# A change to a kernel

A Trainium2 kernel in raw Bass. Each change is traced through the code before it is run; then its result is given, and at the end why.

## The inputs

From the reference program:

~~~python
D_MODEL = 1024
BATCH = 1
SEQ = 512
DEPTH = 1
MIX_WIDTH = D_MODEL
SGU_WIDTH = MIX_WIDTH // 2
SGU_HEADS = 4
SGU_HEAD_DIM = SGU_WIDTH // SGU_HEADS
SGU_CHUNK = 128
RET_WIDTH = MIX_WIDTH - SGU_WIDTH
RET_HEADS = 4
RET_HEAD_DIM = RET_WIDTH // RET_HEADS
RET_CHUNK = 128
ROPE_BASE = 10000.0
IN_WIDTH = 2 * SGU_WIDTH + 4 * RET_WIDTH
IN_SPLITS = (SGU_WIDTH, 2 * SGU_WIDTH, 2 * SGU_WIDTH + RET_WIDTH,
             2 * SGU_WIDTH + 2 * RET_WIDTH, 2 * SGU_WIDTH + 3 * RET_WIDTH)
PEER_HEADS = 8
PEER_N_KEYS = 128
PEER_N_EXPERTS = PEER_N_KEYS * PEER_N_KEYS
PEER_TOPK = 16
PEER_QUERY_DIM = 256
PEER_KEY_DIM = PEER_QUERY_DIM // 2
PEER_TOKEN_BLOCK = 128
LN_EPS = 1e-5
GN_EPS = 1e-5
DEEPNORM_ALPHA = (2.0 * DEPTH) ** 0.25
DEEPNORM_BETA = (8.0 * DEPTH) ** -0.25
kernel_name = "hybrid_sgu_retention_peer_deepnorm"
_drawn_inputs = setup_inputs
def setup_inputs(seed: int = 0) -> dict:
    key = jax.random.key(seed)
    ks = jax.random.split(key, 20)
    f32 = jnp.float32
    nrm = lambda k, shape, scale: jax.random.normal(k, shape, f32) * scale
    base_decay = jnp.asarray(np.log(2.0 ** (5.0 + np.arange(RET_HEADS)) - 1.0), f32)
    return {
        "x": jax.random.normal(ks[0], (BATCH, SEQ, D_MODEL), f32),
        "w_in": nrm(ks[1], (DEPTH, D_MODEL, IN_WIDTH), D_MODEL ** -0.5),
        "sgu_ln_w": 1.0 + nrm(ks[2], (DEPTH, SGU_WIDTH), 0.02),
        "sgu_ln_b": nrm(ks[3], (DEPTH, SGU_WIDTH), 0.02),
        "sgu_w_s": nrm(ks[4], (DEPTH, SGU_HEADS, SGU_CHUNK, SGU_CHUNK), SGU_CHUNK ** -0.5),
        "sgu_b": 1.0 + nrm(ks[5], (DEPTH, SGU_HEADS, SGU_CHUNK), 0.02),
        "ret_decay_fwd": base_decay[None] + nrm(ks[6], (DEPTH, RET_HEADS), 0.05),
        "ret_decay_bwd": base_decay[None] + nrm(ks[7], (DEPTH, RET_HEADS), 0.05),
        "ret_gn_w": 1.0 + nrm(ks[8], (DEPTH, RET_WIDTH), 0.02),
        "w_out": nrm(ks[9], (DEPTH, MIX_WIDTH, D_MODEL), DEEPNORM_BETA * MIX_WIDTH ** -0.5),
        "ln1_w": 1.0 + nrm(ks[10], (DEPTH, D_MODEL), 0.02),
        "ln1_b": nrm(ks[11], (DEPTH, D_MODEL), 0.02),
        "peer_w_q": nrm(ks[12], (DEPTH, D_MODEL, PEER_HEADS * PEER_QUERY_DIM), D_MODEL ** -0.5),
        "peer_sub_keys": nrm(ks[13], (DEPTH, PEER_HEADS, 2, PEER_N_KEYS, PEER_KEY_DIM), PEER_KEY_DIM ** -0.5),
        "peer_u": nrm(ks[14], (DEPTH, PEER_N_EXPERTS, D_MODEL), D_MODEL ** -0.5),
        "peer_v": nrm(ks[15], (DEPTH, PEER_N_EXPERTS, D_MODEL), DEEPNORM_BETA),
        "ln2_w": 1.0 + nrm(ks[16], (DEPTH, D_MODEL), 0.02),
        "ln2_b": nrm(ks[17], (DEPTH, D_MODEL), 0.02),
    }
def setup_inputs(seed=0):
    import zlib
    import numpy as np
    out = dict(_drawn_inputs(seed))
    spreads = {}
    factors = {'sgu_ln_w': 3.209,
     'sgu_ln_b': 3.275,
     'sgu_b': 3.139,
     'ret_gn_w': 3.358,
     'ln2_w': 2.855,
     'ln2_b': 2.874}
    for name, (base, spread) in spreads.items():
        noise = np.random.default_rng([zlib.crc32(name.encode()), seed]).standard_normal(out[name].shape)
        drawn = base * np.exp(spread * noise) if base else spread * noise
        out[name] = __import__('jax').numpy.asarray(drawn.astype(out[name].dtype))
    for name, factor in factors.items():
        out[name] = (out[name] * factor).astype(out[name].dtype)
    return out
~~~

## The kernel

This version passes the check below. Parts that the changes do not touch are left out, as marked.

~~~python
import numpy as np
import concourse.bass as bass
from concourse import mybir
from contextlib import ExitStack
P = 128
SEQ, D = 512, 1024
NT = SEQ // P
KC = D // P
GW = 512
HEADS = 4
PH, TOPK, NK = 8, 16, 128
RING = 6
TILE0 = 4
ZSTAT_ROW = 272
GATHERED = 2
GUNITS = GATHERED * PH
DENSE = (NT - GATHERED) * P
HALF = NK // 2
DPAIRS = 4
FILL = list(range(16, HALF)) + list(range(16))
ROWS = GUNITS * TOPK
GROUPS = DENSE // 8
LAG = 2 * TOPK
EARLY = 4
EARLY_STEP = 16 * EARLY // GROUPS
LATE = HALF // 2 - EARLY
ROUND_ROW = 84
FIRST_ROWS = 9
CHOICES_ROW = 24
LATER_CHOICES = {ROUND_ROW + 1: 7, ROUND_ROW + 6: 8, ROUND_ROW + 12: 9, ROUND_ROW + 18: 10, ROUND_ROW + 24: 11, ROUND_ROW + 90: 12}
QUARTER = HALF // 2
TEAMS = DENSE // 16
SPREAD = ((1, 0), (1, 1))
def team_rows(r, s):
    first = {(0, 1): ROUND_ROW + 1, (1, 0): ROUND_ROW + 31, (1, 1): ROUND_ROW + 61}[r, s]
    return [first + m * 15 // 8 for m in range(TEAMS)]
def teams_after(n):
    return [(r, s, m) for r, s in SPREAD for m, row in enumerate(team_rows(r, s)) if row == n]
def products_after(n):
    return [k for k in range(HALF // 2) if n == team_rows(1, 1)[0] + (k + 2) * 15 // 8]
def sequence(r, n):
    if n < HALF:
        return n if r == 0 else HALF + n - 2 * LATE if n >= 2 * LATE else 2 * HALF + 2 * EARLY + n
    return 2 * HALF * r + n + (2 * EARLY if r == 0 else 0)
SEQUENCE = sorted((sequence(r, n), r, n) for r in range(2) for n in range(0, 2 * HALF, 2))
def chosen_before(n):
    units = [LATER_CHOICES[n]] if n in LATER_CHOICES else []
    if n % TOPK == 2 and n // TOPK + 2 < GUNITS and n // TOPK + 2 not in LATER_CHOICES.values():
        units.append(n // TOPK + 2)
    if n >= CHOICES_ROW and (n - CHOICES_ROW) % 2 == 0 and (n - CHOICES_ROW) // 2 < DENSE // P * PH:
        units.append(GUNITS + (n - CHOICES_ROW) // 2)
    return units
BATCH = 4
WIDE = 4
PAIRS = WIDE * TOPK + (TOPK - WIDE) * WIDE
HEAD_ORDER = list(range(TILE0, PH)) + list(range(TILE0))
ALPHA = 2.0 ** 0.25
EPS = 1e-5
SCALE = float(P) ** -0.5
STRIP = 2 * SEQ - P
NEG = -3.0e38
PIECES = 2
GATE_SCALE = 2.0 ** 14
GV, GU, GQ, GK, GRV, GG = range(6)
GROUP_COL = {GV: 512, GU: 0, GQ: 1024, GK: 1536, GRV: 2048, GG: 2560}
WRING = 4
WPART = 4
def static_jobs():
    jobs = []
    def add(kind, *arg, by):
        jobs.append((kind, arg, by))
    def split(g, *parts):
        for c in parts:
            jobs.append(("split", (g, c), None))
    def transposed(t):
        add("xT", t, 0, by="dve")
        add("xT", t, 1, by="dve")
# ... lines 78 to 109 left out
    def score(h):
        for m in range(NT):
            add("score", h, m, by="dve")
# ... lines 113 to 169 left out
    def gate_round():
        waiting = []
        for n in range(GROUPS):
            jobs.append(("half", (n,), None))
            while waiting and waiting[0] <= EARLY_STEP * (n - 1):
                add("act", 1, LATE + waiting.pop(0) // 16 - 1, by="dve")
            add("gate", n, by="dve")
            jobs.append(("early", (n,), None))
            if EARLY_STEP * (n + 1) // 16 > EARLY_STEP * n // 16:
                waiting.append(EARLY_STEP * (n + 1) // 16 * 16)
        for done in waiting:
            add("act", 1, LATE + done // 16 - 1, by="dve")
# ... lines 182 to 202 left out
    for i, (kind, arg, by) in enumerate(jobs):
# ... lines 204 to 220 left out
        elif kind == "act" and arg[0] == 1 and arg[1] >= LATE:
            b = 6 + arg[1] % 2
        elif scoring and not late:
            b = n_score % 4
            n_score += 1
# ... lines 226 to 231 left out
def layer(nc, x, w_in, sgu_ln_w, sgu_ln_b, sgu_w_s, sgu_b, decay_fwd, decay_bwd, gn_w, w_out, ln1_w, ln1_b,
# ... lines 233 to 238 left out
    ALU, ACT = mybir.AluOpType, mybir.ActivationFunctionType
    AX = mybir.AxisListType
    JOBS, USED, FRONT = static_jobs()
    BANK = {(kind,) + arg: (b, n) for kind, arg, _, b, n in JOBS}
    TEAM = [("team",) + rs + (m,) for rs in SPREAD for m in range(TEAMS)]
    TEAM0 = {rs: k * TEAMS for k, rs in enumerate(SPREAD)}
    ctx = ExitStack()
    with ctx:
        def sb(name, shape, dt=f32):
            return ctx.enter_context(nc.sbuf_tensor(name, shape, dt))
        def sem(name):
            return ctx.enter_context(nc.semaphore(name))
        def parts(name, shape):
            with nc.sbuf_tensor(name, shape, f32r) as view:
                return view
# ... lines 254 to 256 left out
        rows = big[:, :].rearrange("p (s n) -> p s n", n=D)
        urow = [rows[:, s, :] for s in range(RING)]
        vrow = [rows[:, 8 + s, :] for s in range(RING)]
        xlo = parts("x_lo", [P, NT * D])[:, :].rearrange("p (t k n) -> p t k n", t=NT, k=KC)
        xh = sb("xh", [P, NT * D])
        xhi = parts("x_hi", [P, KC * SEQ])[:, :].rearrange("p (k n) -> p k n", k=KC)
        xT = sb("xT", [P, KC, SEQ])
        def w_lo(g):
            return wparts[:, 2 * (g % 2), :, :]
        def w_hi(g):
            return wparts[:, 2 * (g % 2) + 1, :, :]
        def w_full(g):
            return wring[:, 2 * (g % 2), :, :]
# ... lines 270 to 274 left out
        S = pool_mem[:, 0:8192]
# ... lines 276 to 279 left out
        X = pool_mem[:, 4096:20480].rearrange("p (i n) -> p i n", i=HALF)
# ... lines 281 to 292 left out
        ahead, behind = (mix1[:, 2048 + 1024 * i:2048 + 1024 * i + STRIP] for i in range(2))
        acc_rows = [y[:, t * D:(t + 1) * D] for t in range(GATHERED)]
        qh0 = y[:, 2 * D:2 * D + 512].rearrange("p (s q n) -> p s q n", s=2, q=2)
        qh = mix1[:, D:3 * D].rearrange("p (s q n) -> p s q n", s=2, q=2)
        qkT = qk1.rearrange("p (a h n) -> p a h n", a=2, h=HEADS)
        wq = qk1.rearrange("p (s k n) -> p s k n", s=2, k=KC)
        wr = sb("wr", [P, 1024])
        wsT = wr[:, 0:512].rearrange("p (h n) -> p h n", h=HEADS)
        ropet = wr[:, 512:1024].rearrange("p (t a n) -> p t a n", t=NT, a=2)
        xT1 = xT[:, :, :].rearrange("p k n -> p (k n)")
        hT = xT1.rearrange("p (a k n) -> p a k n", a=2, k=KC)
        dring = [y[:, 2048:4096], big[:, 6 * D:8 * D], big[:, 14 * D:16 * D], xT1[:, 0:2048]]
        ohj = wr[:, :].bitcast(f16).rearrange("p (b q n t) -> p b q n t", b=2, q=2, t=4)
        lookd = wr[:, :].bitcast(bf16)
        ohi = sb("ohi", [P, 2, 2, PIECES, HALF, 4], f16)
        grid = sb("grid", [P, NK, 4], f16)
        table = sb("table", [P, TOPK, TOPK], bf16)
        work = sb("work", [P, 512])
        lookg = work[:, 0:256].bitcast(bf16)
        ohi16 = ohi[:].rearrange("p b q c n t -> p b (q c n t)").rearrange(
            "p b (q c n t) -> p b q c n t", q=4, c=PIECES, t=4)
        alpha_ident = ohi[:].rearrange("p b q c n t -> p (b q c n t)")[:, 0:2 * P].bitcast(f32)
        eq16 = work[:, 0:256].bitcast(f16).rearrange("p (q n t) -> p q n t", q=4, t=4)
        eqi = [work[:, 256 * k:256 * k + 256].bitcast(f16).rearrange("p (q n t) -> p q n t", q=2, t=4)
               for k in range(2)]
        ident = sb("ident", [P, P])
        zstat = sb("zstat", [P, 5, 2])
        zsum, zmean, zvar, zscale, zshift = (zstat[:, k, :] for k in range(5))
        zsq = [pool_mem[:, 4096 + a * D:4096 + (a + 1) * D] for a in range(2)]
        iota = sb("iota", [P, NK])
        dec = sb("dec", [P, 10, 2 * HEADS])
        ln_cols = dec[:, 0:2, :]
        dense_sum, dense_sq = (dec[:, 2 + k, 0:4].rearrange("p (a c) -> p a c", a=2) for k in range(2))
        dense_part, dense_mean, dense_var, dense_r, dense_shift = (dec[:, 4 + k, 0:2] for k in range(5))
        st = sb("st", [P, 8, 6])
        mv = sb("mv", [P, 8, 2])
        nw = sb("nw", [P, 4, 8])
# ... lines 330 to 335 left out
        pick = sb("pick", [P, 2, TOPK])
        best = sb("best", [P, GUNITS, TOPK])
        idx = sb("idx", [P, GUNITS, TOPK], i32)
        negmax = sb("negmax", [P, GUNITS])
        esum = sb("esum", [P, GUNITS])
        rsum = sb("rsum", [P, GUNITS])
        dots = sb("dots", [P, 4, TOPK])
        wgt = sb("wgt", [P, 2, TOPK])
        sel = sb("sel", [P, 2, 2, PH, TOPK])
        ohl = sel[:].rearrange("p a b h k -> p (a b h k)").bitcast(f16).rearrange("p (q n t) -> p q n t", q=2, t=4)
        gated = sb("gated", [P, 2 * PH, TOPK])
        minus_key = gated[:].rearrange("p u k -> p (u k)")
        dsum = sb("dsum", [P, 2 * PH])
        selT = sb("selT", [P, 2, DENSE], f16)
        pieces = sb("pieces", [P, DENSE // 4, PIECES, 4], f16)
        gateT = [work[:, 256:512], work[:, 0:256]]
        early_acts = [xh[:, GATHERED * D + 512 * k:GATHERED * D + 512 * k + 512] for k in range(EARLY)]
        ps = ctx.enter_context(nc.psum_tensor("ps", [P, 8, 512], f32))
        acc = [ps[:, 2 * k:2 * k + 2, :].rearrange("p a n -> p (a n)") for k in range(2)]
        full = [sem(f"bank_full{b}") for b in range(8)]
        free = [sem(f"bank_free{b}") for b in range(8)]
        s_x = [sem(f"x_loaded{t}") for t in range(NT)]
        s_w = [[sem(f"weights_loaded{s}_{c}") for c in range(WPART)] for s in range(2)]
        s_whi, s_gvlo, s_wlo = sem("weights_hi_ready"), sem("weights_gv_lo_ready"), sem("weights_lo_ready")
        s_wo = [sem(f"w_out_loaded{s}") for s in range(2)]
        s_wdone = sem("weights_used")
        s_ws, s_keys, s_rope = sem("ws_loaded"), sem("keys_loaded"), sem("rope_loaded")
        s_gain, s_dec, s_ln = sem("gains_loaded"), sem("decay_loaded"), sem("ln_loaded")
        s_const = sem("constants_ready")
        s_xhi, s_xT = sem("xT_hi_ready"), sem("xT_ready")
        s_wsT, s_keysT = sem("wsT_ready"), sem("keysT_ready")
        s_gv, s_vln = sem("gelu_v_ready"), sem("vln_ready")
        s_gu, s_mix = sem("gelu_u_ready"), sem("gating_ready")
        s_adec, s_edec = sem("absdecay_ready"), sem("expdecay_ready")
# ... lines 370 to 373 left out
        s_norm = sem("normalised_ready")
        s_gg = sem("gate_times_gain_ready")
        s_prob, s_rn, s_rT = sem("prob_ready"), sem("retention_ready"), sem("retentionT_ready")
        s_lncol, s_hvar, s_hstat = sem("ln_columns_loaded"), sem("dense_h_variance_ready"), sem("dense_h_scale_ready")
        s_hz = sem("dense_h_normalised")
        s_h, s_hT, s_y = sem("h_ready"), sem("hT_ready"), sem("y_started")
        s_wq = [sem(f"wq_loaded{s}") for s in range(2)]
        s_wqd = sem("wq_used")
        s_qh, s_sc = sem("query_ready"), sem("key_scores_ready")
        s_qh0, s_sc0 = sem("query0_ready"), sem("key_scores0_ready")
        s_best, s_exp = sem("best_ready"), sem("exp_ready")
        s_idx = sem("indices_ready")
        s_u = [sem(f"urow_gathered{s}") for s in range(RING)]
        s_v = [sem(f"vrow_gathered{s}") for s in range(RING)]
        s_dot, s_gel, s_vadd = sem("dots_done"), sem("gelu_ready"), sem("vrows_added")
        s_blk = [sem(f"blocks_loaded{s}") for s in range(DPAIRS)]
        s_vblkd = sem("v_block_used")
        s_chosen, s_off, s_dexp = sem("dense_chosen"), sem("offsets_ready"), sem("dense_exp_ready")
        s_gates, s_selT = sem("gates_ready"), sem("selT_ready")
        s_oh, s_ohl = sem("onehots_ready"), sem("last_eight_onehots_ready")
        s_ohq = sem("last_four_onehots_ready")
        s_act, s_wgtd = sem("dense_gelu_ready"), sem("dense_weights_ready")
        s_gx, s_gl = sem("gate_matrix_ready"), sem("dense_gelu_in_psum")
        s_early, s_earlyd = sem("early_gelu_ready"), sem("early_products_ready")
        s_vdone = sem("experts_added")
        s_alpha, s_zvar, s_zstat = sem("alpha_identity_ready"), sem("dense_variance_ready"), sem("dense_scale_ready")
        s_zn, s_zout = sem("dense_normalised"), sem("dense_output_ready")
        s_ln2, s_out = sem("output_ready"), sem("output_stored")
        peer_u2, peer_v2 = peer_u[0], peer_v[0]
        w_in3 = w_in[0].rearrange("(k p) n -> p k n", p=P)
        w_out3 = w_out[0].rearrange("(k p) n -> p k n", p=P)
        w_q3 = w_q[0].rearrange("(k p) n -> p k n", p=P)
        out3 = out[0].rearrange("(t p) n -> p t n", p=P)
        def w_low(engine, g, c):
            ks = slice(c * KC // WPART, (c + 1) * KC // WPART)
            return engine.tensor_tensor(w_lo(g)[:, ks, :], w_full(g)[:, ks, :], w_hi(g)[:, ks, :].bitcast(f32),
                                        ALU.subtract)
        block = ctx.enter_context(nc.Block())
        @block.sync
        def _(sp):
            def load_group(g, parts=range(WPART)):
                if g >= 2:
                    sp.wait_ge(s_wdone, g - 1)
                c0, n = GROUP_COL[g], KC // WPART
                for c in parts:
                    sp.dma_start(w_full(g)[:, c * n:(c + 1) * n, :], w_in3[:, c * n:(c + 1) * n, c0:c0 + GW]
                                 ).then_inc(s_w[g % 2][c], 16)
            def load_x(t):
                sp.dma_start(xh[:, t * D:(t + 1) * D], x[0, t * P:(t + 1) * P, :]).then_inc(s_x[t], 16)
# ... lines 423 to 428 left out
            for t in range(2, NT):
                load_x(t)
            for i, row in enumerate((sgu_ln_w[0], sgu_ln_b[0], gn_w[0], sgu_b[0].rearrange("h l -> (h l)"))):
                sp.dma_start(gains[:, i, :], row.partition_broadcast(P)).then_inc(s_gain, 16)
            load_group(GU)
# ... lines 434 to 450 left out
            sp.wait_ge(s_scored, 1)
            for n, h in enumerate(list(range(TILE0)) + HEAD_ORDER):
                if n >= 2:
                    sp.wait_ge(s_wqd, n - 1)
# ... lines 455 to 489 left out
        def _(pool):
            nc.gpsimd.memset(ident[:], 0.0).then_inc(s_const, 1)
            nc.gpsimd.iota(iota[:], pattern=[[1, NK]], base=0, channel_multiplier=0,
                           allow_small_or_imprecise_dtypes=True).then_inc(s_const, 1)
            pool.wait_ge(s_const, 2)
            nc.gpsimd.affine_select(out=ident[:], in_=ident[:], compare_op=ALU.not_equal, fill=1.0, base=0,
                                    pattern=[[-1, P]], channel_multiplier=1).then_inc(s_const, 1)
            for g in range(GU, GG + 1):
                for c in range(WPART):
                    pool.wait_ge(s_whi, WPART * g + c + 1)
                    w_low(nc.gpsimd, g, c).then_inc(s_wlo, 1)
                if g == GK:
                    pool.wait_ge(s_mix, HEADS)
                    nc.gpsimd.iota(ahead, pattern=[[1, STRIP]], base=-(SEQ - P), channel_multiplier=-1,
                                   allow_small_or_imprecise_dtypes=True).then_inc(s_const, 1)
            pool.wait_ge(s_gain, 64)
            for t in range(NT):
                pool.wait_ge(s_gate, t + 1)
                nc.gpsimd.tensor_tensor(gate[:, t, :], gate[:, t, :], gains[:, 2, :], ALU.mult).then_inc(s_gg, 1)
            pool.wait_ge(s_gg, NT)
            for h in range(HEADS):
                pool.wait_ge(s_norm, h + 1)
                o = rnorm[:, h, :].rearrange("p (c n) -> p c n", c=NT)
                nc.gpsimd.tensor_tensor(o, o, gate[:, :, h * P:(h + 1) * P], ALU.mult).then_inc(s_rn, 1)
            pool.wait_ge(s_rT, HEADS)
            def gather_u(n):
                u, e = divmod(n, TOPK)
                if e == 0:
                    pool.wait_ge(s_idx, u + 1)
                if n >= RING:
                    pool.wait_ge(s_dot, n - RING + 1)
                nc.gpsimd.indirect_dma_start(urow[n % RING], None, peer_u2,
                                             bass.IndirectOffsetOnAxis(ap=idx[:, u, e:e + 1], axis=0)
                                             ).then_inc(s_u[n % RING], 16)
            def gather_v(n):
                u, e = divmod(n, TOPK)
                if n == 0:
                    pool.wait_ge(s_wdone, 8)
                if n >= RING:
                    pool.wait_ge(s_vadd, n - RING + 1)
                nc.gpsimd.indirect_dma_start(vrow[n % RING], None, peer_v2,
                                             bass.IndirectOffsetOnAxis(ap=idx[:, u, e:e + 1], axis=0)
                                             ).then_inc(s_v[n % RING], 16)
            for n in range(ROWS + LAG):
                if n < ROWS:
                    gather_u(n)
                if n >= LAG:
                    gather_v(n - LAG)
        @block.scalar
        def _(act):
            A = nc.scalar
            def copy(dst, src):
                return A.activation(dst, src, ACT.Copy)
            def exps(u):
                act.wait_ge(s_best, u + 1)
                A.activation(best[:, u, :], best[:, u, :], ACT.Exp, bias=negmax[:, u:u + 1],
                             accum_out=esum[:, u:u + 1]).then_inc(s_exp, 1)
            act.wait_ge(s_const, 3)
            A.activation(alpha_ident, ident[:], ACT.Copy, scale=ALPHA).then_inc(s_alpha, 1)
            A.activation(dots[:, 0, 0:1], ident[:, 0:1], ACT.Gelu)
            for kind, arg, by, b, n in JOBS:
                if kind == "scale":
                    t = arg[0]
                    act.wait_ge(s_h, 2 * t + 2)
                    A.activation(acc_rows[t], xh[:, t * D:(t + 1) * D], ACT.Copy, scale=ALPHA).then_inc(s_y, 1)
                    continue
                if kind in ("early", "expert"):
                    continue
                if kind == "dnorm":
                    a = arg[0] - GATHERED
                    act.wait_ge(s_hstat, a + 1)
                    for half in range(2):
                        z = xh[:, arg[0] * D + half * 512:arg[0] * D + half * 512 + 512]
                        A.activation(z, z, ACT.Identity, scale=dense_r[:, a:a + 1], bias=dense_shift[:, a:a + 1])
                        A.drain().then_inc(s_hz, 1)
                    continue
                if kind == "half":
# ... lines 567 to 574 left out
                    A.drain()
                    A.activation(four, four, ACT.Relu, bias=1.0, scale=-1.0).then_inc(s_ohq, 1)
                    continue
                if kind == "onehot":
# ... lines 579 to 582 left out
                    A.drain()
                    A.activation(ohl, ohl, ACT.Relu, bias=1.0, scale=-1.0)
                    A.drain().then_inc(s_ohl, 1)
                    continue
# ... lines 587 to 596 left out
                if kind == "split":
# ... lines 598 to 601 left out
                    continue
                if by != "act" and kind not in ("xT", "act"):
                    continue
                act.wait_ge(full[b], n + 1)
                bank = ps[:, b, :]
                bank4 = bank.rearrange("p (c n) -> p c n", c=4)
                if kind == "xT":
# ... lines 609 to 616 left out
                elif kind == "gu":
                    A.activation(mixT[:, arg[0], :], bank, ACT.Gelu).then_inc(free[b], 1)
                    A.drain().then_inc(s_gu, 1)
                    if arg[0] == 3:
                        act.wait_ge(s_adec, 1)
                        A.activation(dec[:, 3, :], dec[:, 2, :], ACT.Exp, scale=-1.0).then_inc(s_edec, 1)
                elif kind == "qkT":
                    w, t = arg
# ... lines 625 to 639 left out
                elif kind == "out":
                    t, half = arg
                    a = t - GATHERED
                    A.activation(xh[:, t * D + half * 512:t * D + half * 512 + 512], bank, ACT.Copy,
                                 accum_out=dense_sum[:, a, half:half + 1])
                    if half == 1:
                        A.drain()
                        A.activation(dense_part[:, a:a + 1], dense_sum[:, a, 0:1], ACT.Copy, scale=-1.0 / D)
                        A.drain()
                        A.activation(dense_mean[:, a:a + 1], dense_sum[:, a, 1:2], ACT.Identity, scale=-1.0 / D,
                                     bias=dense_part[:, a:a + 1])
                        A.drain()
                        for c in range(2):
                            b_, _ = BANK["out", t, c]
                            A.activation(ps[:, b_, :], ps[:, b_, :], ACT.Square, bias=dense_mean[:, a:a + 1],
                                         accum_out=dense_sq[:, a, c:c + 1]).then_inc(free[b_], 1)
                        A.drain().then_inc(s_hvar, 1)
                elif kind == "hT" and arg[0] >= GATHERED:
# ... lines 658 to 660 left out
                    for i in range(4):
                        k = 4 * half + i
                        last = A.activation(hT[:, 1, k, (t - GATHERED) * P:(t - GATHERED + 1) * P], bank4[:, i, :],
                                            ACT.Identity, scale=ln_cols[:, 0, k:k + 1], bias=ln_cols[:, 1, k:k + 1])
                    last.then_inc(free[b], 1)
                    A.drain().then_inc(s_hT, 1)
# ... lines 667 to 705 left out
                elif kind == "team":
                    _, s, m = arg
                    if m == 0:
                        act.wait_ge(s_vblkd, QUARTER * (s + 1))
                    A.activation(X[:, QUARTER * s:QUARTER * (s + 1), 16 * m:16 * m + 16],
                                 bank.rearrange("p (t i) -> p i t", t=16), ACT.Copy,
                                 scale=1.0 / GATE_SCALE).then_inc(free[b], 1)
                    if m == TEAMS - 1:
                        A.drain().then_inc(s_gx, 1)
                elif kind == "selT":
                    a = arg[0]
                    copy(selT[:, 0:2, a * P:(a + 1) * P], bank4[:, 0:2, :])
                    copy(gateT[0][:, a * P:(a + 1) * P], bank4[:, 2, :]).then_inc(free[b], 1)
                    A.drain().then_inc(s_selT, 1)
                    if a == 1:
                        A.activation(minus_key, selT[:, 1, :], ACT.Copy, scale=-1.0)
                        A.drain()
            act.wait_ge(s_vdone, 1)
            for a in range(2):
                z = xh[:, (GATHERED + a) * D:(GATHERED + a + 1) * D]
                A.activation(z, acc[a], ACT.Copy, accum_out=zsum[:, a:a + 1])
                A.drain()
                A.activation(zmean[:, a:a + 1], zsum[:, a:a + 1], ACT.Copy, scale=-1.0 / D)
                A.drain()
                A.activation(zsq[a], z, ACT.Square, bias=zmean[:, a:a + 1], accum_out=zvar[:, a:a + 1])
            A.drain().then_inc(s_zvar, 1)
            act.wait_ge(s_zstat, 1)
            for a in range(2):
                z = xh[:, (GATHERED + a) * D:(GATHERED + a + 1) * D]
                for c in (0, 512):
                    A.activation(z[:, c:c + 512], z[:, c:c + 512], ACT.Identity, scale=zscale[:, a:a + 1],
                                 bias=zshift[:, a:a + 1]).then_inc(s_zn, 1)
            for t in range(GATHERED):
                for half in range(2):
                    act.wait_ge(s_ln2, 2 * t + half + 1)
                    c = half * 512
                    act.dma_start(out3[:, t, c:c + 512], acc_rows[t][:, c:c + 512]).then_inc(s_out, 16)
        @block.vector
        def _(dve):
            V = nc.vector
            fence = V.drain
            def rstd(var, n, post=None):
                v, r, a = nw[:, 0, 0:n], nw[:, 3, 0:n], nw[:, 1, 0:n]
                if n == 1:
                    neg_half = st[:, 7, 0:1]
                half = nw[:, 2, 0:n].bitcast(i32)
                fence()
                V.tensor_scalar(v, var, EPS, None, ALU.add)
# ... lines 754 to 771 left out
            def layer_norm(z, w, b, done=None, known=0):
# ... lines 773 to 779 left out
                for i in range(n):
# ... lines 781 to 783 left out
                    last = V.scalar_tensor_tensor(z[:, c], z[:, c], r, b[:, c], ALU.mult, ALU.add)
                    if done is not None and i < n - 1:
                        last.then_inc(done, 1)
                return last
# ... lines 788 to 822 left out
            for kind, arg, by, b, n in JOBS[:FRONT]:
# ... lines 824 to 837 left out
                if kind == "norm":
# ... lines 839 to 841 left out
                    for g in (h - 1, h):
                        b_ = BANK["read", g][0]
                        for c in range(NT):
                            i = NT * (g % 2) + c
                            last = V.tensor_scalar(rnorm[:, g, c * P:(c + 1) * P], ps[:, b_, c * P:(c + 1) * P],
                                                   mv[:, i, 0:1], r[:, i:i + 1], ALU.subtract, ALU.mult)
                        last.then_inc(free[b_], 1)
# ... lines 849 to 909 left out
            def residual(t, half):
                b, n = BANK["out", t, half]
                if half == 0:
                    dve.wait_ge(s_x[t], 32)
                dve.wait_ge(full[b], n + 1)
                z = xh[:, t * D + half * 512:t * D + half * 512 + 512]
                V.scalar_tensor_tensor(z, z, ALPHA, ps[:, b, :], ALU.mult, ALU.add).then_inc(free[b], 1)
            def first_norm(t, known=0):
                fence()
                layer_norm(xh[:, t * D:(t + 1) * D], lnp[:, 0, :], lnp[:, 1, :], s_h, known).then_inc(s_h, 1)
            def dense_norm(t):
                a = t - GATHERED
                var = dense_var[:, a:a + 1]
                dve.wait_ge(s_hvar, a + 1)
                V.tensor_tensor(var, dense_sq[:, a, 0:1], dense_sq[:, a, 1:2], ALU.add)
                fence()
                V.tensor_scalar(var, var, 1.0 / D, None, ALU.mult)
                r = rstd(var, 1)
                V.tensor_copy(dense_r[:, a:a + 1], r)
                V.tensor_tensor(dense_shift[:, a:a + 1], dense_mean[:, a:a + 1], r, ALU.mult)
                fence().then_inc(s_hstat, 1)
            def top16(src, values, index, spare):
                V.max(values[:, 0:8], src)
                fence()
                V.max_index(index[:, 0:8], values[:, 0:8], src)
                V.match_replace(spare, values[:, 0:8], src, NEG)
                fence()
                V.max(values[:, 8:16], spare)
                fence()
                V.max_index(index[:, 8:16], values[:, 8:16], spare)
# ... lines 940 to 954 left out
            def positions():
                p = posb[:, 0, :, :]
                V.tensor_scalar(posab[:, 0, 0, :], pos[:, BATCH, :], 4, None, ALU.logical_shift_right)
                V.tensor_scalar(posab[:, 0, 1, :], pos[:, BATCH, :], 15, None, ALU.bitwise_and)
                fence()
                V.tensor_copy(p, posab[:, 0])
# ... lines 961 to 1008 left out
            def choose_dense(n):
                i, a = divmod(n, 2)
                h = HEAD_ORDER[i]
                dve.wait_ge(s_sc, 2 * i + 2)
                choose(S4[:, GATHERED + a, 2 * h:2 * h + 2, :], gated[:, a * PH + h, :], n % BATCH, True)
                fence().then_inc(s_chosen, 1)
                if n % BATCH == BATCH - 1:
                    pruned_positions()
                    look_up(slice(0, BATCH), lookd,
                            lambda s: sel[:, s % 2, :, HEAD_ORDER[(n - BATCH + 1 + s) // 2], :])
            def dense_offsets():
                V.tensor_copy(dsum[:], gated[:, :, 0])
                fence()
                V.tensor_tensor(gated[:], gated[:], dsum[:].unsqueeze(2).broadcast_to([P, 2 * PH, TOPK]),
                                ALU.subtract).then_inc(s_off, 1)
            def dense_gates():
                dve.wait_ge(s_dexp, 1)
                V.tensor_reduce(dsum[:], gated[:], AX.X, ALU.add)
                fence()
                V.tensor_scalar(dsum[:], dsum[:], 1.0 / GATE_SCALE, None, ALU.mult)
                fence()
                V.reciprocal(dsum[:], dsum[:])
                fence()
                V.tensor_tensor(gated[:], gated[:], dsum[:].unsqueeze(2).broadcast_to([P, 2 * PH, TOPK]),
                                ALU.mult).then_inc(s_gates, 1)
            def product_row(n):
                u, e = divmod(n, TOPK)
                dve.wait_ge(s_u[n % RING], 16 * (1 + n // RING))
                V.tensor_tensor_reduce(out=urow[n % RING], in0=urow[n % RING],
                                       in1=xh[:, u // PH * D:(u // PH + 1) * D], scale=1.0, scalar=0.0,
                                       op0=ALU.mult, op1=ALU.add, accum_out=dots[:, u % 4, e:e + 1]).then_inc(s_dot, 1)
            def weights(u):
                dve.wait_ge(s_exp, u + 1)
                V.reciprocal(rsum[:, u:u + 1], esum[:, u:u + 1])
                fence()
                dve.wait_ge(s_gel, u + 1)
                V.scalar_tensor_tensor(wgt[:, u % 2, :], dots[:, u % 4, :], rsum[:, u:u + 1], best[:, u, :],
                                       ALU.mult, ALU.mult)
                fence()
            def add_row(n):
                u, e = divmod(n, TOPK)
                t = u // PH
                if n == 0:
                    dve.wait_ge(s_y, GATHERED)
                if e == 0:
                    weights(u)
                dve.wait_ge(s_v[n % RING], 16 * (1 + n // RING))
                V.scalar_tensor_tensor(acc_rows[t], vrow[n % RING], wgt[:, u % 2, e:e + 1], acc_rows[t],
                                       ALU.mult, ALU.add).then_inc(s_vadd, 1)
                fence()
            def both(part, width):
                return part.unsqueeze(1).broadcast_to([P, 2, width, 4])
            def spread(row, n, width):
                return selT[:, row, 8 * n:8 * n + 8].rearrange("p (q t) -> p q t", q=2).unsqueeze(2).broadcast_to(
                    [P, 2, width, 4])
            def first_key(n):
                V.tensor_tensor(eqi[n % 2], spread(0, n, HALF), both(grid[:, 0:HALF, :], HALF), ALU.is_equal)
            def gate_rows(n):
                if n + 1 < GROUPS:
                    first_key(n + 1)
                V.tensor_tensor(ohj[:, n % 2, 0:1], spread(1, n, NK)[:, 0:1], both(grid[:], NK)[:, 0:1], ALU.is_equal)
                V.tensor_tensor(ohi[:, n % 2].rearrange("p q c n t -> p q c (n t)"),
                                eqi[n % 2].rearrange("p q n t -> p q (n t)").unsqueeze(2).broadcast_to(
                                    [P, 2, PIECES, HALF * 4]),
                                pieces[:, 2 * n:2 * n + 2].rearrange("p q c t -> p (q c) t").unsqueeze(2).broadcast_to(
                                    [P, 2 * PIECES, HALF, 4]), ALU.mult)
                fence().then_inc(s_oh, 1)
# ... lines 1076 to 1092 left out
            def gate_pieces():
                for c in range(PIECES):
                    piece = pieces[:, :, c, :]
                    whole, rest = (gateT[k % 2].rearrange("p (g t) -> p g t", t=4) for k in (c, c + 1))
                    V.tensor_copy(piece, whole)
                    if c < PIECES - 1:
                        fence()
                        V.tensor_tensor(rest, whole, piece, ALU.subtract)
                    fence()
            def dense_weights(n):
                b, used_ = BANK["gate", n]
                dve.wait_ge(full[b], used_ + 1)
                if n == 0:
                    dve.wait_ge(s_act, 1)
                x3 = X[:, :, 8 * n:8 * n + 8]
                V.scalar_tensor_tensor(x3, ps[:, b, :].rearrange("p (t i) -> p i t", t=8), 1.0 / GATE_SCALE, x3,
                                       ALU.mult, ALU.mult).then_inc(free[b], 1)
            def gated_gelu(n):
                b, _ = BANK["act", 1, n]
                if n % TEAMS == 0:
                    dve.wait_ge(s_gx, n // TEAMS + 1)
                x3 = X[:, 2 * n:2 * n + 2, :]
                if n >= LATE:
                    dve.wait_ge(s_early, n - LATE + 1)
                    V.tensor_tensor(x3, early_acts[n - LATE].rearrange("p (i n) -> p i n", i=2), x3, ALU.mult
                                    ).then_inc(s_earlyd, 1)
                    return
                dve.wait_ge(s_gl, n + 1)
                V.tensor_tensor(x3, ps[:, b, :].rearrange("p (i n) -> p i n", i=2), x3, ALU.mult).then_inc(free[b], 1)
            def dense_scale():
                dve.wait_ge(s_zvar, 1)
                V.tensor_scalar(zvar[:], zvar[:], 1.0 / D, None, ALU.mult)
                r = rstd(zvar[:], 2)
                V.tensor_copy(zscale[:], r)
                V.tensor_tensor(zshift[:], zmean[:], r, ALU.mult)
                fence().then_inc(s_zstat, 1)
            def dense_outputs():
                for k in range(4):
                    dve.wait_ge(s_zn, k + 1)
                    z = xh[:, (2 * GATHERED + k) * 512:(2 * GATHERED + k + 1) * 512]
                    c = slice(k % 2 * 512, (k % 2 + 1) * 512)
                    V.tensor_tensor(z, z, lnp2[:, 0, c], ALU.mult)
                    fence()
                    V.tensor_tensor(z, z, lnp2[:, 1, c], ALU.add).then_inc(s_zout, 1)
            def finish(z):
                return layer_norm(z, lnp2[:, 0, :], lnp2[:, 1, :], s_ln2)
# ... lines 1139 to 1155 left out
            for n in range(ROWS + LAG):
                for c in chosen_before(n) if n < ROWS else ():
                    if c < GUNITS:
                        choose_gathered(c)
                    else:
                        choose_dense(c - GUNITS)
                if n == 54:
                    dense_offsets()
# ... lines 1164 to 1167 left out
                    gate_pieces()
                    first_key(0)
                    fence()
                    for g in range(GROUPS):
                        gate_rows(g)
                        if g:
                            dense_weights(g - 1)
                    dense_weights(GROUPS - 1)
                    fence().then_inc(s_wgtd, 1)
                for r, s, m in teams_after(n):
                    team_rows_of(r, s, m)
                for k in products_after(n):
                    gated_gelu(k)
                if FIRST_ROWS <= n < ROWS:
                    product_row(n)
                if n >= LAG:
                    add_row(n - LAG)
                if n == ZSTAT_ROW:
                    dense_scale()
                if n == PH * TOPK + LAG:
                    dve.wait_ge(s_ln, 64)
                    finish(acc_rows[0]).then_inc(s_ln2, 1)
                    fence()
            dense_outputs()
            finish(acc_rows[1]).then_inc(s_ln2, 1)
        @block.tensor
        def _(pe):
            T = nc.tensor
            def product(dst, lhs, rhs, n):
                for i in range(n):
                    last = T.matmul(dst, lhs(i), rhs(i), start=(i == 0), stop=(i == n - 1))
                return last
            def project(dst, g, first, x_of, w_of, x_left=True):
                xs, ws = (lambda k: x_of(xhi4, k), lambda k: x_of(xlo, k)), (w_hi(g), w_lo(g))
                for n, (xp, wp) in enumerate(((0, 0), (1, 0), (0, 1))):
                    for k in range(KC):
                        if first and k % (KC // WPART) == 0 and n != 1:
                            c = k * WPART // KC
                            if n == 0:
# ... lines 1207 to 1215 left out
            def project_tokens(dst, g, t):
                return project(dst, g, t == 0, lambda x_, k: x_[:, t, k, :], lambda w_, k: w_[:, k, :])
            def group(half):
                pe.wait_ge(s_wo[half], 16)
                return wring[:, 2 + half, :, :]
            xhi4 = xhi.rearrange("p k (t n) -> p t k n", t=NT)
            def bank_of(k):
                return ps[:, k, :].rearrange("p (c n) -> p c n", c=4)
            def block_of(r, n):
                pair, side = divmod(sequence(r, n), 2)
                pe.wait_ge(s_blk[pair % DPAIRS], 16 * (1 + pair // DPAIRS))
                return dring[pair % DPAIRS][:, side * D:(side + 1) * D]
            pe.wait_ge(s_const, 3)
            for kind, arg, by, b, n in JOBS:
                if kind in ("split", "norm", "scale", "gelu", "gates", "onehot", "half", "dnorm"):
                    continue
                if kind == "early":
                    for m in range(EARLY_STEP * arg[0], EARLY_STEP * (arg[0] + 1)):
# ... lines 1234 to 1237 left out
                        cols = block_of(1, 2 * n_ + q).rearrange("p (k n) -> p k n", k=KC)
                        last = T.matmul(ps[:, b, q * DENSE:(q + 1) * DENSE], cols[:, k, :], hT[:, 1, k, :],
                                        start=(k == 0), stop=(k == KC - 1))
                        if q == 1 and k == KC - 1:
# ... lines 1242 to 1245 left out
                if kind == "expert":
# ... lines 1247 to 1261 left out
                    continue
                if n and not (kind == "out" and arg[0] < 2):
                    pe.wait_ge(free[b], n)
                bank = ps[:, b, :]
                bank4 = bank.rearrange("p (c n) -> p c n", c=4)
                used = None
                if kind == "xT":
# ... lines 1269 to 1271 left out
                    for i in range(4):
                        k = 4 * half + i
                        last = T.transpose(bank4[:, i, :], xh[:, t * D + k * P:t * D + (k + 1) * P], ident[:])
                elif kind == "gv":
                    t = arg[0]
# ... lines 1277 to 1279 left out
                elif kind == "wsT":
                    pe.wait_ge(s_ws, 16)
                    for h in range(HEADS):
                        last = T.transpose(bank4[:, h, :], ws_raw[:, h, :], ident[:])
                elif kind == "keysT":
                    if arg[0] == 0:
                        pe.wait_ge(s_keys, 16)
                    for i in range(4):
                        last = T.transpose(bank4[:, i, :], keys_raw[:, 4 * arg[0] + i, :], ident[:])
                elif kind == "gu":
                    c = arg[0]
# ... lines 1291 to 1355 left out
                elif kind == "hT":
# ... lines 1357 to 1361 left out
                    for i in range(4):
                        k = 4 * half + i
                        last = T.transpose(bank4[:, i, :], xh[:, t * D + k * P:t * D + (k + 1) * P], ident[:])
                elif kind == "query0":
                    h = arg[0]
# ... lines 1367 to 1406 left out
                elif kind == "selT":
                    a = arg[0]
                    if a == 0:
                        pe.wait_ge(s_alpha, 1)
                        for k in range(4):
                            pe.wait_ge(free[k], USED[k])
                            for i in range(4):
                                T.matmul(bank_of(k)[:, i, :],
                                         hT[:, 1, k % 2 * 4 + i, k // 2 * P:(k // 2 + 1) * P], alpha_ident,
                                         start=(i == 0), stop=False)
                    pe.wait_ge(s_gates, 1)
                    T.transpose(bank4[:, 0, :], sel[:, a, 0].rearrange("p h k -> p (h k)"), ident[:])
                    T.transpose(bank4[:, 1, :], sel[:, a, 1].rearrange("p h k -> p (h k)"), ident[:])
                    last = T.transpose(bank4[:, 2, :], gated[:, a * PH:(a + 1) * PH, :].rearrange("p h k -> p (h k)"),
                                       ident[:])
                elif kind == "gate":
                    n_ = arg[0]
# ... lines 1424 to 1439 left out
                            pe.wait_ge(s_ohl, g + 1)
                        for c in range(PIECES):
                            last = T.matmul(bank[:, t * QUARTER:(t + 1) * QUARTER], hot[:, t // 4 % 2, :, t % 4],
                                            ohi16[:, g % 2, t // 4, c, :, t % 4],
                                            start=(c == 0), stop=(c == PIECES - 1))
                last.then_inc(full[b], 1)
                if kind == "query0" or (kind == "query" and arg[1] == 1):
                    T.drain().then_inc(s_wqd, 1)
                if used:
                    T.drain().then_inc(s_wdone, 1)
                if kind == "out" and arg == (NT - 1, 1):
                    T.drain().then_inc(s_wdone, 2)
                if kind == "score" and arg == (HEADS - 1, NT - 1):
                    T.drain().then_inc(s_scored, 1)
            T.drain().then_inc(s_vdone, 1)
_INS = ["x", "w_in", "sgu_ln_w", "sgu_ln_b", "sgu_w_s", "sgu_b", "ret_decay_fwd", "ret_decay_bwd", "ret_gn_w",
        "w_out", "ln1_w", "ln1_b", "peer_w_q", "peer_sub_keys", "peer_u", "peer_v", "ln2_w", "ln2_b"]
def kernel(**inputs):
    import numpy as _np
    import concourse.bacc as _bacc
    from concourse import mybir as _mybir
    from concourse.bass_utils import run_bass_kernel_spmd as _run
    nc = _bacc.Bacc("TRN2", target_bir_lowering=False, num_devices=1, dynamic_dma_scratch_size=8192)
    arrays, args = {}, []
    for name in _INS:
        a = _np.ascontiguousarray(inputs[name])
        arrays[f"in_{name}_dram"] = a
        args.append(nc.dram_tensor(f"in_{name}_dram", a.shape, _mybir.dt.from_np(a.dtype), kind="ExternalInput").ap())
    half = P // 2
    inv = _np.float32(10000.0) ** (-_np.arange(half, dtype=_np.float32) / _np.float32(half))
    ang = _np.arange(SEQ, dtype=_np.float32)[:, None] * inv[None, :].astype(_np.float32)
    table = _np.stack([_np.cos(ang), _np.sin(ang)], axis=1).astype(_np.float32)
    table = _np.ascontiguousarray(table.reshape(NT, P, 2, half).transpose(1, 0, 2, 3))
    arrays["rope_dram"] = table
    args.append(nc.dram_tensor("rope_dram", table.shape, _mybir.dt.float32, kind="ExternalInput").ap())
    columns = _np.stack([inputs[name][0].reshape(KC, P).T for name in ("ln1_w", "ln1_b")], axis=1)
    arrays["ln1_columns_dram"] = _np.ascontiguousarray(columns)
    args.append(nc.dram_tensor("ln1_columns_dram", columns.shape, _mybir.dt.float32, kind="ExternalInput").ap())
    blocks = _np.ascontiguousarray(inputs["peer_u"][0].reshape(NK, NK, KC, P).transpose(0, 3, 2, 1))
    pairs = (blocks, inputs["peer_v"][0].reshape(NK, NK, D))
    for name, table in zip(("u_pairs_dram", "v_pairs_dram"), pairs):
        table = _np.ascontiguousarray(table.reshape(HALF, 2, P, D).transpose(0, 2, 1, 3).reshape(HALF, P, 2 * D))
        arrays[name] = table
        args.append(nc.dram_tensor(name, table.shape, _mybir.dt.float32, kind="ExternalInput").ap())
    out = nc.dram_tensor("out_dram", (1, SEQ, D), _mybir.dt.float32, kind="ExternalOutput").ap()
    layer(nc, *args, out)
    r = _run(nc, [arrays], core_ids=[0])
    return r.results[0]["out_dram"]
~~~

## The check

Each version is built for the chip and then run in the instruction-level simulator with its race detector on. The run must end, and the outputs must be finite and agree with the reference within bounds. A version can fail by a data race, a semaphore race, a deadlock, NaN or inf, wrong values, a read of memory that it has not written, or a refusal by the build. The simulator fills memory that was never written with NaN and refuses most reads of bytes that still belong to an earlier tile.

## Change 1, to the kernel above

~~~diff
--- before.py
+++ after.py
@@ -11,7 +11,9 @@
 PH, TOPK, NK = 8, 16, 128
 RING = 6
 TILE0 = 4
-ZSTAT_ROW = 272
+ZSTAT_ROW = 264
+ZOUT_ROW = 270
+SUM_ROW = 284
 GATHERED = 2
 GUNITS = GATHERED * PH
 DENSE = (NT - GATHERED) * P
@@ -21,6 +23,7 @@
 ROWS = GUNITS * TOPK
 GROUPS = DENSE // 8
 LAG = 2 * TOPK
+TAIL_ROWS = list(range(229, 251, 2))
 EARLY = 4
 EARLY_STEP = 16 * EARLY // GROUPS
 LATE = HALF // 2 - EARLY
@@ -311,6 +314,7 @@
         lookg = work[:, 0:256].bitcast(bf16)
         ohi16 = ohi[:].rearrange("p b q c n t -> p b (q c n t)").rearrange(
             "p b (q c n t) -> p b q c n t", q=4, c=PIECES, t=4)
+        diag = wr[:, 0:4 * P].rearrange("p (s n) -> p s n", s=4)
         alpha_ident = ohi[:].rearrange("p b q c n t -> p (b q c n t)")[:, 0:2 * P].bitcast(f32)
         eq16 = work[:, 0:256].bitcast(f16).rearrange("p (q n t) -> p q n t", q=4, t=4)
         eqi = [work[:, 256 * k:256 * k + 256].bitcast(f16).rearrange("p (q n t) -> p q n t", q=2, t=4)
@@ -351,6 +355,7 @@
         gateT = [work[:, 256:512], work[:, 0:256]]
         early_acts = [xh[:, GATHERED * D + 512 * k:GATHERED * D + 512 * k + 512] for k in range(EARLY)]
         ps = ctx.enter_context(nc.psum_tensor("ps", [P, 8, 512], f32))
+        tail_acc = ps[:, 4:6, :].rearrange("p a n -> p (a n)")
         acc = [ps[:, 2 * k:2 * k + 2, :].rearrange("p a n -> p (a n)") for k in range(2)]
         full = [sem(f"bank_full{b}") for b in range(8)]
         free = [sem(f"bank_free{b}") for b in range(8)]
@@ -386,6 +391,8 @@
         s_u = [sem(f"urow_gathered{s}") for s in range(RING)]
         s_v = [sem(f"vrow_gathered{s}") for s in range(RING)]
         s_dot, s_gel, s_vadd = sem("dots_done"), sem("gelu_ready"), sem("vrows_added")
+        s_wgt, s_diag = sem("row_weights_ready"), sem("weight_diagonal_ready")
+        s_pv = sem("vrow_in_psum")
         s_blk = [sem(f"blocks_loaded{s}") for s in range(DPAIRS)]
         s_vblkd = sem("v_block_used")
         s_chosen, s_off, s_dexp = sem("dense_chosen"), sem("offsets_ready"), sem("dense_exp_ready")
@@ -525,8 +532,10 @@
                 u, e = divmod(n, TOPK)
                 if n == 0:
                     pool.wait_ge(s_wdone, 8)
-                if n >= RING:
-                    pool.wait_ge(s_vadd, n - RING + 1)
+                if n - RING in TAIL_ROWS:
+                    pool.wait_ge(s_pv, TAIL_ROWS.index(n - RING) + 1)
+                elif n >= RING:
+                    pool.wait_ge(s_vadd, n - RING + 1 - sum(m < n - RING for m in TAIL_ROWS))
                 nc.gpsimd.indirect_dma_start(vrow[n % RING], None, peer_v2,
                                              bass.IndirectOffsetOnAxis(ap=idx[:, u, e:e + 1], axis=0)
                                              ).then_inc(s_v[n % RING], 16)
@@ -720,6 +729,14 @@
                     if a == 1:
                         A.activation(minus_key, selT[:, 1, :], ACT.Copy, scale=-1.0)
                         A.drain()
+            def diagonals(u):
+                act.wait_ge(s_wgt, u - GUNITS + 3)
+                for k, m in enumerate(TAIL_ROWS):
+                    if m // TOPK == u:
+                        if k >= 4:
+                            act.wait_ge(s_pv, k - 3)
+                        A.activation(diag[:, k % 4, :], ident[:], ACT.Copy,
+                                     scale=wgt[:, u % 2, m % TOPK:m % TOPK + 1]).then_inc(s_diag, 1)
             act.wait_ge(s_vdone, 1)
             for a in range(2):
                 z = xh[:, (GATHERED + a) * D:(GATHERED + a + 1) * D]
@@ -729,12 +746,14 @@
                 A.drain()
                 A.activation(zsq[a], z, ACT.Square, bias=zmean[:, a:a + 1], accum_out=zvar[:, a:a + 1])
             A.drain().then_inc(s_zvar, 1)
+            diagonals(GUNITS - 2)
             act.wait_ge(s_zstat, 1)
             for a in range(2):
                 z = xh[:, (GATHERED + a) * D:(GATHERED + a + 1) * D]
                 for c in (0, 512):
                     A.activation(z[:, c:c + 512], z[:, c:c + 512], ACT.Identity, scale=zscale[:, a:a + 1],
                                  bias=zshift[:, a:a + 1]).then_inc(s_zn, 1)
+            diagonals(GUNITS - 1)
             for t in range(GATHERED):
                 for half in range(2):
                     act.wait_ge(s_ln2, 2 * t + half + 1)
@@ -1052,6 +1071,8 @@
                     dve.wait_ge(s_y, GATHERED)
                 if e == 0:
                     weights(u)
+                    if u >= GUNITS - 2:
+                        fence().then_inc(s_wgt, 1)
                 dve.wait_ge(s_v[n % RING], 16 * (1 + n // RING))
                 V.scalar_tensor_tensor(acc_rows[t], vrow[n % RING], wgt[:, u % 2, e:e + 1], acc_rows[t],
                                        ALU.mult, ALU.add).then_inc(s_vadd, 1)
@@ -1180,15 +1201,20 @@
                     gated_gelu(k)
                 if FIRST_ROWS <= n < ROWS:
                     product_row(n)
-                if n >= LAG:
+                if n >= LAG and n - LAG not in TAIL_ROWS:
                     add_row(n - LAG)
+                if n == ZOUT_ROW:
+                    dense_outputs()
+                if n == SUM_ROW:
+                    dve.wait_ge(s_pv, len(TAIL_ROWS))
+                    V.tensor_tensor(acc_rows[1], tail_acc, acc_rows[1], ALU.add)
+                    fence()
                 if n == ZSTAT_ROW:
                     dense_scale()
                 if n == PH * TOPK + LAG:
                     dve.wait_ge(s_ln, 64)
                     finish(acc_rows[0]).then_inc(s_ln2, 1)
                     fence()
-            dense_outputs()
             finish(acc_rows[1]).then_inc(s_ln2, 1)
         @block.tensor
         def _(pe):
@@ -1452,6 +1478,15 @@
                 if kind == "score" and arg == (HEADS - 1, NT - 1):
                     T.drain().then_inc(s_scored, 1)
             T.drain().then_inc(s_vdone, 1)
+            for k in (4, 5):
+                pe.wait_ge(free[k], USED[k])
+            for k, m in enumerate(TAIL_ROWS):
+                pe.wait_ge(s_diag, k + 1)
+                pe.wait_ge(s_v[m % RING], 16 * (1 + m // RING))
+                for half in range(2):
+                    last = T.matmul(ps[:, 4 + half, :], diag[:, k % 4, :], vrow[m % RING][:, half * 512:(half + 1) * 512],
+                                    start=(k == 0), stop=(k == len(TAIL_ROWS) - 1))
+                last.then_inc(s_pv, 1)
 _INS = ["x", "w_in", "sgu_ln_w", "sgu_ln_b", "sgu_w_s", "sgu_b", "ret_decay_fwd", "ret_decay_bwd", "ret_gn_w",
         "w_out", "ln1_w", "ln1_b", "peer_w_q", "peer_sub_keys", "peer_u", "peer_v", "ln2_w", "ln2_b"]
 def kernel(**inputs):
~~~

### Trace

1. The diff in order:
- Constants: `ZSTAT_ROW` 272 to 264; new `ZOUT_ROW` 270, `SUM_ROW` 284; `TAIL_ROWS` = 229, 231, ..., 249 (11 rows).
- `diag`: a view of `wr[:, 0:512]`, four 128-column f32 slots.
- `tail_acc`: PSUM banks 4 and 5 as [P, 1024].
- Semaphores `s_wgt`, `s_diag`, `s_pv`.
- `gather_v`: slot reuse waits on `s_pv` for tail rows, else on `s_vadd` with a reduced count.
- ACT: `diagonals(u)`, called for units 14 and 15.
- `add_row`: a fence incrementing `s_wgt` for u >= 14.
- DVE loop: tail rows skipped, `dense_outputs` moved to 270, PSUM sum added at 284.
- PE: after `s_vdone`, waits on `free[4]`, `free[5]`, then 22 matmuls.

2. Arithmetic. The matmul gives `diag.T @ vrow`, so partition p receives wgt[p] * vrow[p, n]. Row m has u = m // 16: rows 229 to 239 (six) are unit 14, rows 241 to 249 (five) are unit 15, and both have t = 1, so `acc_rows[1]` is the right target. The 11 products accumulate with `start` at k = 0 in each bank and `stop` at k = 10. Off-diagonal zeros multiply gathered rows, all 128 partitions of which the DMA writes. Nothing is lost or counted twice: `add_row` is skipped exactly for `n - LAG in TAIL_ROWS`.

3. Do skipped rows drop an e == 0 action? `weights(14)` sits at row 224 and `weights(15)` at row 240. Both are even and not tail rows. `s_wgt` becomes 1 at n = 256 and 2 at n = 272; ACT waits `u - GUNITS + 3` = 1 and 2. The increments are on a drain after the write. `wgt` slot 0 (unit 14) and slot 1 (unit 15) are never rewritten later, since no unit 16 exists.

4. `s_vadd` counts. Gather 234 waits for row 228: 229 - 0 = 229 increments, rows 0..228. Gather 236 waits for row 230: 231 - 1 = 230, rows 0..228 and 230. Gather 254 waits for row 248: 249 - 10 = 239, rows through 248 less ten tails. Exact. Gather 235 waits `s_pv` 1, gather 245 (row 239) waits 6, gather 251 (row 245) waits 9, gather 255 (row 249) waits 11. Printed code has no other `s_vadd` wait, and thresholds up to 229 mean the same as before.

5. Is `s_pv` a valid release of `vrow` and `diag`? It is attached to the second half's matmul. The Trainium skill's TensorE page says matmuls start and complete in program order, so the first half is complete as well. PE waits `s_v[m % RING]` at `16 * (1 + m // RING)`: row 229 is slot 1, value 624; row 249 is slot 3, value 672. The next gather into a slot follows `s_pv`, so no two DMAs on one `s_v` are in flight. DVE's next read of slot 5 is row 251, at 672, with 233, 239 and 245 all counted.

6. `diag` slots. Slot k % 4 is rewritten for k >= 4 after `s_pv >= k - 3`, that is, matmul k - 4 done. For k = 4 the value is 1, for k = 6 it is 3, for k = 10 it is 7. PE reads after `s_diag >= k + 1`, incremented by the activation itself. What else lives in `wr`? `wsT`, `ropet`, `lookd` and `ohj`. `choose_dense` ends at n = 54 and team rows end at 145 + 28 = 173. DVE work before n = 256 is ordered by `s_wgt`; PE reads of `ohj` end before the drain incrementing `s_vdone`, on which ACT has waited. ACT's own one-hot writes feed those PE reads. `ident` has its own tensor and is not overwritten in printed lines.

7. Banks 4 and 5. PE waits `free[k] >= USED[k]`. The same form guards banks 0 to 3 before they become accumulators. Printed consumers each increment `free` once per use: `team` on ACT, `dense_weights`, `gated_gelu` below `LATE`, the `out` squares. The late act jobs use banks 6 and 7 (`b = 6 + arg[1] % 2`), not 4 or 5. The code that fills `USED` is among the left-out lines; job indices n count prior uses, and nothing printed contradicts a total. After `s_vdone`, ACT reads banks 0 to 3, PE writes 4 and 5: different banks. DVE reads 4 and 5 only after `s_pv >= 11`, with no later PE write. Hence no collision.

8. Operand legality. The PE operands are f32 in SBUF, with 512 columns filling one bank. The DVE sum has one PSUM input and one SBUF input, which the PSUM page allows. The ACT scale is a [128, 1] f32 pointer, an operand the ScalarE page provides. No allocation grows in SBUF or PSUM, and three more semaphores leave the visible total below the 256 on the core, of which some are reserved.

9. Deadlock, first part. Does ACT reach `s_zvar`? Its jobs need at most product row 255 on DVE (n = 255) and `s_vdone`, whose DVE products end at 145 + 33*15//8 = 206. DVE at n = 264 waits `s_zvar`, which ACT raises before any diagonal. `diagonals(14)` waits `s_wgt` 1 (n = 256), then `s_pv` 1 and 2 for k = 4, 5. Those need rows 229 and 231, gathered after rows 223 and 225 are added (n = 255, 257). All precede 264, so ACT then meets `s_zstat` without a cycle.

10. Deadlock, second part. DVE at 270 waits `s_zn`. Reaching 270 needs gather 238, behind gathers 235 and 237, which need `s_pv` 1 and 2; diagonals 0 and 1 come before ACT's `s_zstat` wait. At n = 272 DVE needs row 240, behind gather 239, which needs `s_pv` 3: diagonal 2 is issued and row 233 needs only row 227. `s_wgt` 2 is raised before row 240's `s_v` wait. Gather 247 needs `s_pv` 7, hence diagonal 6, whose `s_pv` wait is 3. Gather 253 needs `s_pv` 10; gather 255 needs 11, whose row 249 was released by `s_pv` 8. At n = 284 DVE waits `s_pv` 11, needing gather 249, behind gather 248, which needs row 242, added at n = 274. No circular wait.

11. Moved and added DVE work. `dense_scale` at 264 precedes `dense_outputs` at 270. `lnp2` was already read at n = 160 after `s_ln >= 64`. `dense_outputs` touches the dense half of `xh`, whereas rows touch `y`. The `s_zout` stores have their waits in left-out lines, and an earlier increment only releases them sooner. The sum at 284 follows `add_row(252)`, which ends in a fence, and is fenced before row 253. The last norm follows row 255.

12. Weighing. The riskiest access is ACT's write into `wr` over the one-hot operands, closed by `act.wait_ge(s_vdone, 1)` together with `s_wgt`. Next is PE's takeover of banks 4 and 5, closed by `pe.wait_ge(free[k], USED[k])`, with the unseen computation of `USED` as the residual doubt. The ring counts and the wait graph close exactly. The forecast is a pass.

Verdict before the run: it passes the check (chance of passing: 88 in 100).

### Result

The version passed the check. It also gave the right result on a Trainium2 chip.

## Why change 1 passed

A near version deadlocked:

~~~text
DeadlockException: Deadlock detected!
simulate(): machine quiescent with 6 timeline(s) still parked — deadlock:
  Core 0: ACT is stuck at I-3755 (EventSemaphore, just before kernel.py:738): row_weights_ready (Sem195) is 1 and must be >= 2. Everything found on this core that adds to it has run; DVE I-7549 (Drain, just before kernel.py:1077) is the last in program order.
  Core 0: PE is stuck at I-12970 (EventSemaphore, just before kernel.py:1487): weight_diagonal_ready (Sem196) is 5 and must be >= 6. ACT I-3756 (Activation, kernel.py:738) would add 1, but comes 1 instruction after I-3755, where ACT is stuck; 5 more instructions would add to it.
[cut]
~~~

From that version to this one:

~~~diff
--- before.py
+++ after.py
@@ -24,5 +24,5 @@
 GROUPS = DENSE // 8
 LAG = 2 * TOPK
-TAIL_ROWS = list(range(230, 252, 2))
+TAIL_ROWS = list(range(229, 251, 2))
 EARLY = 4
 EARLY_STEP = 16 * EARLY // GROUPS
~~~

The easiest place to break is the coupling between skipped rows and `weights(u)`. The call and its `fence().then_inc(s_wgt, 1)` sit inside `add_row` under `if e == 0:`, while the loop skips `add_row` for every row in `TAIL_ROWS`. With `range(229, 251, 2)` all tail rows are odd. Rows 224 and 240, where units 14 and 15 begin, still run, so `s_wgt` reaches 2.

The near version used `range(230, 252, 2)`, which contains 240. `add_row(240)` was never emitted, nor were `weights(15)` and its drain. Only row 224 incremented `s_wgt`, which fits "row_weights_ready (Sem195) is 1 and must be >= 2" with DVE I-7549 as the last adder. ACT stuck at I-3755 is `diagonals(15)` at its first wait. Rows 230 to 238 had given five diagonals, so PE waited for the sixth, row 240: "weight_diagonal_ready (Sem196) is 5 and must be >= 6".

The rule comes from the code and the message: a wait needs an increment that is actually emitted. The near version's message is from the simulator; its chip run is not run. This version ran correctly on the chip.

The trace in hindsight. The forecast was right. Step 3 decided it: it asked whether skipping rows drops an e == 0 action and placed the two units at rows 224 and 240, outside the odd list. Steps 9 and 10 then followed the remaining waits, and their counts recompute. Step 7 left open how `USED` is filled and step 11 left open the waits of the `s_zout` stores, both in left-out lines; the pass in the simulator and the right result on the chip show no fault from either in those runs.

To carry over. When iterations of a loop are moved to another engine by skipping a helper, check whether any skipped index also triggers the helper's once-per-group work, here the weights and their semaphore increment at `e == 0`.
